# A change to a kernel

A Trainium2 kernel in raw Bass. Each change is traced through the code before it is run; then its result is given, and at the end why.

## The inputs

From the reference program:

~~~python
D_MODEL = 1024
BATCH = 1
SEQ = 256
DEPTH = 2
HEAD_DIM = 64
BLOCK = 128
LRU_WIDTH = D_MODEL // 2
LRU_BLOCKS = 8
LRU_BLOCK = LRU_WIDTH // LRU_BLOCKS
CONV_WIDTH = 4
LRU_C = 8.0
FOX_HEADS = (D_MODEL // 2) // HEAD_DIM
DIL_HEADS = (D_MODEL // 2) // HEAD_DIM
DIL_PATTERN = ((128, 1), (512, 4), (2048, 16))
SWA_Q_HEADS = (D_MODEL // 2) // HEAD_DIM
SWA_KV_HEADS = 2
SWA_WINDOW = 128
MEM_LEN = 256
XA_HEADS = 4
XA_HEAD_DIM = D_MODEL // XA_HEADS
D_FF = 4 * D_MODEL
ROPE_THETA = 10000.0
EPS = 1e-6
N_EVEN = (DEPTH + 1) // 2
N_ODD = DEPTH // 2
FOX_W = FOX_HEADS * HEAD_DIM
DIL_W = DIL_HEADS * HEAD_DIM
SWA_QW = SWA_Q_HEADS * HEAD_DIM
SWA_KW = SWA_KV_HEADS * HEAD_DIM
AB_IN = 2 * LRU_WIDTH + 3 * FOX_W + FOX_HEADS
AB_MIX = LRU_WIDTH + FOX_W
CD_IN = 3 * DIL_W + SWA_QW + 2 * SWA_KW
CD_MIX = DIL_W + SWA_QW
DEPTH_2 = 1
GRID_W = 64
N_Q_HEADS = 8
N_KV_HEADS = 2
ATTN_WIDTH = N_Q_HEADS * HEAD_DIM
KV_WIDTH = N_KV_HEADS * HEAD_DIM
Q_BLOCK = 128
DN_HEADS = 8
def setup_inputs(seed=0):
    out = dict(first_inputs(seed))
    for name, value in second_inputs(seed + 1).items():
        if name != "x":
            out[name + "_2"] = value
    return out
def setup_inputs(seed=0):
    import zlib
    import numpy as np
    out = dict(_drawn_inputs(seed))
    spreads = {}
    factors = {'lru_b_a': 8.0,
     'lru_b_i': 3.425,
     'cd_sink': 8.0,
     'xa_norm': 3.073,
     'b_ada_2': 5.005,
     'norm1_w_2': 3.358,
     'q_norm_w_2': 8.0,
     'k_norm_w_2': 8.0,
     'dn_norm_w_2': 7.719,
     'norm2_w_2': 3.332}
    for name, (base, spread) in spreads.items():
        noise = np.random.default_rng([zlib.crc32(name.encode()), seed]).standard_normal(out[name].shape)
        drawn = base * np.exp(spread * noise) if base else spread * noise
        out[name] = __import__('jax').numpy.asarray(drawn.astype(out[name].dtype))
    for name, factor in factors.items():
        out[name] = (out[name] * factor).astype(out[name].dtype)
    return out
~~~

## The kernel

This version passes the check below. Parts that the changes do not touch are left out, as marked.

~~~python
import math
from contextlib import ExitStack
import numpy as np
import concourse.bass as bass
from concourse import mybir
F32 = mybir.dt.float32
ALU = mybir.AluOpType
ACT = mybir.ActivationFunctionType
AX = mybir.AxisListType
P = 128
S = 256
D = 1024
DC = D // P
# ... lines 14 to 26 left out
COLS = {}
# ... lines 28 to 36 left out
CONS = {}
NCON = 0
for _name, _n in (("ones", P), ("eps", 1), ("ident", P), ("rot2", P),
# ... lines 40 to 44 left out
def constants():
    c = np.zeros((P, NCON), np.float32)
    def put(name, a):
        at, n = CONS[name]
        a = np.asarray(a, np.float32).reshape(a.shape[0], -1)
        c[:a.shape[0], at:at + n] = a
    i = np.arange(P)
    put("ident", np.eye(P))
    put("ones", np.ones((P, P)))
# ... lines 54 to 103 left out
    for layer in range(2):
# ... lines 105 to 133 left out
def program(nc, a, out, plan):
    ctx = ExitStack()
    with ctx:
        def sb(name, n):
            return ctx.enter_context(nc.sbuf_tensor(name, [P, n], F32))
        def sem(name):
            return ctx.enter_context(nc.semaphore(name))
# ... lines 141 to 145 left out
        pb = ctx.enter_context(nc.psum_tensor("pb", [P, 8, 512], F32))
        def view(t, at, *shape):
            v = t[:, at:at + math.prod(shape)]
# ... lines 149 to 153 left out
        def col(name, i=0, n=1):
            at = COLS[name][0] + i
            return cols[:, at:at + n]
        def con(name, *shape):
            return view(cons, CONS[name][0], *(shape or (CONS[name][1],)))
        ident, ones, eps = con("ident"), con("ones"), con("eps")
# ... lines 160 to 166 left out
        sq, epsm = view(arena, 8192, DC, S), view(more, 1152, P)
# ... lines 168 to 219 left out
        units = [(a["w_dense"][u], *size) for u, size in enumerate(plan[0])]
# ... lines 221 to 232 left out
        def slot_ap(u):
            w, nr, ncol = units[u]
            t, at = slot_at(slot_of[u])
            if u >= NDENSE:
                return t[:, at:at + UNIT]
            return t[:, at:at + (nr // P) * ncol].rearrange("p (c n) -> p c n", n=ncol)
# ... lines 239 to 246 left out
        filled = [sem(f"bank_filled{i}") for i in range(8)]
# ... lines 248 to 251 left out
        ws_ready, q_copied, q_ready = sem("weights_and_rows_summed"), sem("first_product_copied"), sem("quarters")
        norm_sq, h_ready = sem("norm_squares"), sem("h_ready")
        sum_ready, raw_ready = sem("squares_summed"), sem("raw_rows")
        mn_ready = sem("mem_normed")
        pads, uc_ready, gin_ready, gth_ready = sem("pads_zeroed"), sem("u_convolved"), sem("gelu_inner"), sem("gelu_tanh")
        hb_ready, ly_ready, la_ready = sem("half_biases"), sem("lru_exponent"), sem("lru_decay")
        lw_ready, lx_ready, lru_out = sem("lru_ratio"), sem("lru_root"), sem("lru_out")
        sp_abs, sp_exp, f_ready = sem("softplus_abs"), sem("softplus_exp"), sem("forget_cumulated")
        rot_ready = sem("rotated")
        mx_ready, p_ready, pn_ready, pt_ready = sem("row_max"), sem("probs_raw"), sem("probs_scaled"), sem("probs_turned")
        hid_ready = sem("mlp_squared")
        c_tanh, c_ready, ada_ready = sem("c_tanh"), sem("c_silu"), sem("modulation_rows_summed")
        cin_ready, cv_ready, cvt_ready, cvs_ready = sem("conv_in"), sem("convolved"), sem("conv_tanh"), sem("conv_silu")
        l2_sq, l2_ready = sem("head_squares"), sem("head_normed")
        ba_th, g_ready, gc_ready, gx_ready = sem("beta_tanh"), sem("log_decay"), sem("cumulated"), sem("decay_rate")
        dd_ready, dec_ready, er_ready = sem("decay_diff"), sem("decay_exp"), sem("decay_row_exp")
        kg_ready, kd_ready, ekd_ready, ekx_ready = sem("decayed_kq"), sem("decayed_k_rows"), sem("tile_decay"), sem("tile_exp")
        dn_ready, dzt_ready = sem("delta_gated"), sem("dz_tanh")
        mg_ready = sem("merged")
        rt_mx, rt_e, aff_ready = sem("router_max"), sem("router_exp"), sem("affinity")
        sel_ready, P_ready, PG_ready = sem("selection"), sem("one_hot"), sem("one_hot_gated")
        eth_ready, eg_ready, hg_ready = sem("expert_tanh"), sem("expert_gate"), sem("expert_hidden")
        fin_out = sem("result_chunks")
        dve_step, act_step = sem("dve_step"), sem("act_step")
        blocks_out, blocks_in, inv_out = sem("blocks_stored"), sem("blocks_loaded"), sem("inverses_stored")
        tc_in, tt_in, t64_in = sem("small_inverses_loaded"), sem("diagonals_loaded"), sem("wide_inverses_loaded")
        one_ready, tt_zero, t64_zero, solved = sem("identity"), sem("diagonals_zeroed"), sem("wide_zeroed"), sem("solved")
        inv_ready, s_zero = sem("head_roots_inverted"), sem("states_zeroed")
        blk_d, inv_d, invT_d = (nc.dram_tensor(name, (P, NB * NB), F32).ap() for name in ("blocks", "inverses", "inverses_turned"))
        block = ctx.enter_context(nc.Block())
        fillings = {}
        marks = [0] * 8
        taken = [0] * 8
        unit_read = {}
        STAGES = [("fox", 8), ("xa0", 4), ("dil", 8), ("swa", 8), ("xa1", 4), ("gqa", 8)]
        HEADS = dict(STAGES)
        FIRST_HEAD = {}
        for _s, _h in STAGES:
            FIRST_HEAD[_s] = sum(HEADS[s] for s in FIRST_HEAD)
        CAUSAL = {"fox": "m_fox", "dil": "m_dil", "swa": "m_swa"}
# ... lines 292 to 297 stand in the diff
        product_done, down_unit = {}, {}
        def wide_sum(k):
            return wsum[2][:, k, :] if k < 3 else rs[:, :]
        NORMS = ("ab", "mem", "xa0", "mlp0", "cd", "xa1", "mlp1", "final", "n1", "n2")
        SUMMED = ("mem", "xa0", "mlp0", "cd", "xa1", "mlp1", "final")
        FOLDED = ("mlp0", "cd", "mlp1")
        def raw(k):
            return (lru_w_, rtp)[k // 4][:, S * (k % 4):S * (k % 4) + S]
        PAIRS = [gq[:, 0:2, :], gq[:, 2:4, :], gk]
        QROOT, QINV = rtp[0:16, 512:768], rtp[0:16, 768:1024]
        def at_n(h):
            return 8 * (h % 2) + 2 * (h // 2)
        def rows_of(g, n=NB):
            return slice(n * g, n * g + n)
        def copied(eng, *names):
            for name in names:
                b, _, use = fillings[name]
                eng.wait_ge(freed[b], use)
        def outs(stage):
            step = 1 if stage in WIDE else 2
            return [f"o{FIRST_HEAD[stage] + h}" for h in range(0, HEADS[stage], step)]
        def second(d):
            return 1 - d
        def first(item):
            return FIRST_HEAD[item[0]] + 2 * item[1]
        def half(h):
            return slice(HD * (h % 2), HD * (h % 2) + HD)
        @block.tensor
        def _(pe):
            at, bank, hs = [0], [0], [0]
            def fill(name, b=None):
                if b is None:
                    b = bank[0]
                    bank[0] = (b + 1) % 4
                if taken[b]:
                    pe.wait_ge(freed[b], taken[b])
                taken[b] += 1
                fillings[name] = (b, None, taken[b])
                return pb[:, b, :]
            def mark(ins, name, complete=True, u=None):
                b, _, use = fillings[name]
                marks[b] += 1
                ins.then_inc(filled[b], 1)
                if complete:
                    fillings[name] = (b, marks[b], use)
                if u is not None:
                    unit_read[u] = (b, marks[b])
            def take():
                while at[0] in ada_units:
                    at[0] += 1
                u = at[0]
                at[0] += 1
                pe.wait_ge(loaded[slot_of[u]], 16 * nth[u])
                return slot_ap(u), u
            def mm(o, l, r, st, sp):
                return nc.tensor.matmul(o, l, r, start=st, stop=sp)
            def chunk_wait(signal):
# ... lines 355 to 377 stand in the diff
                mark(mm(ps[:, 0:S], ones, squares_[:, 0, :], True, True), f"norm_{tag}")
            def rows(tag, lhs, w, u, c0, n):
                for t in range(TT):
                    ps = fill(f"{tag}{t}")
                    for k in range(DC):
                        last = mm(ps[:, 0:n], (lhs(k) if callable(lhs) else lhs[:, k, :])[:, t * P:(t + 1) * P], w[:, k, c0:c0 + n],
                                  k == 0, k == DC - 1)
                    mark(last, f"{tag}{t}", u=u if t == TT - 1 else None)
            def twice(tag, w):
                for g in range(2):
                    ps = fill(f"{tag}{g}")
                    for k in range(DC):
                        last = mm(ps[:, 0:S], w[:, k, g * P:(g + 1) * P], hT[:, k, :], k == 0, k == DC - 1)
                    mark(last, f"{tag}{g}")
            def norm(tag, sq=sq):
                ps = fill(f"norm_{tag}")
                for c in range(DC):
                    pe.wait_ge(norm_sq, 8 * NORMS.index(tag) + c + 1)
                    last = mm(ps[:, 0:S], ones, sq[:, c, :], c == 0, c == DC - 1)
                mark(last, f"norm_{tag}")
            gate_unit = [None, None]
            def gates(n, part, parts, b=None):
                if part == 0:
                    if n % 2 == 0:
                        gate_unit[0] = take()
                    gate_unit[1] = fill(f"sg{n // 2}_{n % 2}", b)
                (w, u), ps = gate_unit
                for m in range(2 * DC * part // parts, 2 * DC * (part + 1) // parts):
                    j, k = divmod(m, DC)
                    c = 2 * (n % 2) + j
                    last = mm(ps[:, j * S:(j + 1) * S], w[:, k, c * P:(c + 1) * P], hT[:, k, :], k == 0, k == DC - 1)
                if part == parts - 1:
                    mark(last, f"sg{n // 2}_{n % 2}", u=u if n % 2 else None)
            proj = {}
            def open_projection(tag):
                proj["w"] = [take(), take()]
                proj["tag"] = tag
                proj["banks"] = [fill(f"{tag}{b // 2}_{b % 2}", b) for b in range(4)]
            def project(k, half_=None, first=False, final=False):
                for c in range(DC) if half_ is None else range(4 * half_, 4 * half_ + 4):
                    w, u = proj["w"][c // 4]
                    last = nc.tensor.matmul(proj["banks"][c // 2][:, (c % 2) * S:(c % 2 + 1) * S],
                                            w[:, k, (c % 4) * P:(c % 4 + 1) * P], yT[:, k, :],
                                            start=first and c % 2 == 0, stop=final, skip_group_check=True)
                    if final and c % 2:
                        mark(last, f"{proj['tag']}{c // 4}_{c % 4 // 2}", u=u if c % 4 == 3 else None)
            def between_fox(h, part):
# ... lines 425 to 428 left out
                elif h < 6:
                    copied(pe, f"o{2 * (h - 4)}")
                    project(h, part)
                elif h + part == 7:
# ... lines 433 to 444 left out
            def paired(items, ready, between):
                def scores(item):
                    stage, p = item
                    if p == 0:
                        ready[stage]()
# ... lines 450 to 489 left out
                for i, item in enumerate(items):
# ... lines 491 to 498 left out
            def attention(stage, ready, between=None):
# ... lines 500 to 509 left out
                def scores(h):
                    n = h0 + h
                    ps = fill(f"s{n}", 4 + n % 2)
                    for qb in range(2):
                        ops = operands(h)
                        for j, (q, k) in enumerate(ops):
# ... lines 516 to 539 left out
                ready()
# ... lines 541 to 591 left out
            def combine(e):
                copied(pe, f"dn{e}", f"pg{e}")
                for c in range(2):
                    for q in range(4):
                        last = nc.tensor.matmul(pb[:, 4 + q, c * S:(c + 1) * S], yq[quad(q), e % 2, c * P:(c + 1) * P],
# ... lines 597 to 602 left out
            ready = chunk_wait(h_ready)
            ps = fill("ab_f")
            for k in range(DC):
                ready(k)
                last = mm(ps[0:8, 0:S], w_f[:, k, :], hT[:, k, :], k == 0, k == DC - 1)
            mark(last, "ab_f")
            columns("ab_u", hT)
            columns("ab_gate", hT)
# ... lines 611 to 618 left out
            columns("ab_q", hT)
            columns("ab_k", hT)
# ... lines 621 to 629 left out
            project(7, final=True)
            def cross(layer):
                columns(f"xk{layer}_0_", raw, ready=lambda k: pe.wait_ge(mn_ready, 9 * layer + k + 1), banks=(5, 6))
                norm_of_sum(f"xa{layer}")
                columns(f"xk{layer}_1_", raw)
                for i in range(2):
                    w, u = take()
                    rows(f"xv{layer}_{i}_", raw, w, u, 0, 512)
                ready = chunk_wait(h_ready)
                columns(f"xq{layer}_0_", hT, ready=ready)
                columns(f"xq{layer}_1_", hT)
                open_projection(f"xo{layer}_")
                stage = f"xa{layer}"
                attention(stage, lambda: copied(
                    pe, *(f"x{t}{layer}_{i}_{j}" for t in "qkv" for i in range(2) for j in range(2))),
                    lambda h, part: between_cross(stage, h, part))
                project(5)
                copied(pe, *outs(stage))
                project(6)
                project(7, final=True)
            def modulation(i):
                pe.wait_ge(ada_ready, i + 1)
                ps = fill(f"ada{i}", 4)
                for f in range(4):
                    last = mm(ps[:, f:f + 1], ada_acc[:, i % 4, f * P:(f + 1) * P], ones[:, 0:1], True, True)
                mark(last, f"ada{i}")
            def mlp(layer):
                raw_columns(f"up{layer}_0_", f"mlp{layer}")
                ready = chunk_wait(h_ready)
                for i in range(8):
                    if i:
                        columns(f"up{layer}_{i}_", hT, ready=ready if i == 1 else None)
                    if i in ADA_TURN:
                        modulation(6 * layer + ADA_TURN.index(i))
                for i in range(8):
                    side_, g = divmod(i, 4)
                    if g == 0:
                        pq = [fill(f"pq{layer}_{side_}_{j}", 4 * side_ + j) for j in range(4)]
                    w, u = take()
                    down_unit[layer, i] = u
                    h = hid[:, 8 * g:8 * g + 8, :]
                    rows_ = {"11": lambda k: h[:, k, TOK[0]], "12": lambda k: h[:, 4 + k, TOK[0]], "22": lambda k: h[:, 4 + k, TOK[1]]}
                    rows_ |= {f"s{j + 1}": lambda k, j=j: hsum[j][:, k, :] for j in range(4)}
                    cols_ = {"11": lambda k: w[:, k, FEAT[0]], "21": lambda k: w[:, 4 + k, FEAT[0]], "22": lambda k: w[:, 4 + k, FEAT[1]],
# ... lines 674 to 682 stand in the diff
                            if side_ == 0 and n < 2 and k % 2 == 0:
                                pe.wait_ge(hid_ready, 16 * layer + 4 * g + 2 * n + k // 2 + 1)
# ... lines 685 to 700 stand in the diff
            mlp(0)
            ready = chunk_wait(h_ready)
            def turned(*rs):
                for r in rs:
                    copied(pe, *(("cd_qc0", "cd_qc1", "cd_kc0", "cd_kc1", "cd_qd0", "cd_qd1")[r:r + 1]
                                 or ("cd_kd0", "cd_kd1")))
                    ps = fill(f"rot{r}")
                    mark(mm(ps, con("rot1"), zr[:, 2 * r:2 * r + 2, :], True, True), f"rot{r}")
            raw_columns("cd_qc", "cd")
            columns("cd_kc", hT, ready=ready)
            turned(0, 1)
            w, u = take()
            rows("cd_vc", hT, w, u, 0, 512)
            turned(2, 3)
            columns("cd_qd", hT)
            w, u = take()
            twice("cd_kd", w)
            turned(4, 5)
            rows("cd_vd", hT, w, u, 2 * P, P)
            turned(6)
            def dil_ready():
                copied(pe, "cd_vc0", "cd_vc1")
                pe.wait_ge(rot_ready, 4)
            def swa_ready():
                copied(pe, "cd_vd0", "cd_vd1")
                pe.wait_ge(rot_ready, 7)
            open_projection("cdo")
            paired(CD, {"dil": dil_ready, "swa": swa_ready}, between_cd)
            copied(pe, *outs("swa"))
            project(7, final=True)
            cross(1)
            mlp(1)
            sums = [fill("norm_final"), fill("norm_n1")]
            pe.wait_ge(sum_ready, SUMMED.index("final") + 1)
            mm(sums[0][:, 0:S], ones, sq[:, 0, :], True, False)
# ... lines 736 to 744 stand in the diff
                for k in range(DC):
                    if t == 0:
                        ready(k)
                    last = mm(ps[:, 32 * t:32 * t + 32], hT[:, k, t * P:(t + 1) * P], w_ba[:, k, :], k == 0, k == DC - 1)
            mark(last, "ba")
            columns("dk", hT)
            columns("dq", hT)
            columns("aq", hT)
            pe.wait_ge(g_ready, 1)
            ps = fill("gc")
            for t in range(TT):
                for d in range(2):
                    mm(ps[:, 16 * t + 8 * d:16 * t + 8 * d + 8], cum[:, d, :], gl[:, t, 8 * d:8 * d + 8], True, True)
                last = mm(ps[:, 32 + 16 * t:48 + 16 * t], ones, gl[:, t, :], True, True)
            mark(last, "gc")
            def head_sums(tag, chunks, b=None):
                ps = fill(f"{tag}_sum", b)
                for i, (c, sq_, count) in enumerate(chunks):
                    pe.wait_ge(l2_sq, count)
                    last = mm(ps[0:16, 0:S], ehd[:, c, :], sq_, i == 0, i == len(chunks) - 1)
                mark(last, f"{tag}_sum")
            def head_spread(tag, order, inverse, count, b=None):
                pe.wait_ge(inv_ready, count)
                for r in order:
                    ps = fill(f"{tag}{r}", None if b is None else b + r)
                    for j in range(2):
                        c = 2 * (2 * r + j)
                        for i in range(2):
                            last = mm(ps[half(i), j * S:(j + 1) * S], ident[0:16, c + i:c + i + 1].broadcast_to([16, HD]),
                                      inverse, True, True)
                    mark(last, f"{tag}{r}")
            head_sums("l2", [(4 + c, sqk[:, c, :], 1 + c // 2) for c in range(4)]
                      + [(c, sqk[:, 4 + c, :], 3 + c // 2) for c in range(4)])
            w, u = take()
            twice("ak", w)
            head_spread("l2", (2, 3, 0, 1), rs[0:16, :], 1)
# ... lines 781 to 797 left out
            for i, tag in enumerate(("dv", "dz")):
# ... lines 799 to 829 left out
            def one(b, rows_, at, n, l, r):
                return mm(pb[rows_, b, at:at + n], l, r, True, True)
# ... lines 832 to 949 left out
            columns("wo0_", sga, ready=lambda k: pe.wait_ge(mg_ready, k // 2 + 1))
            columns("wo1_", sga)
            norm("n2")
            ready = chunk_wait(h_ready)
            ps = fill("router")
            for k in range(DC):
                ready(k)
# ... lines 957 to 999 left out
        def full(eng, name):
            b, m, _ = fillings[name]
            eng.wait_ge(filled[b], m)
            return pb[:, b, :], freed[b]
# ... lines 1004 to 1008 left out
        def _(sp):
# ... lines 1010 to 1034 left out
            for u in range(len(units)):
                w, nr, ncol = units[u]
                t, at = slot_at(slot_of[u])
# ... lines 1038 to 1051 left out
                elif before is not None:
                    b, m = unit_read[before]
                    sp.wait_ge(filled[b], m)
                n = nr // P * ncol
                sp.dma_start(t[:, at:at + n], w[:, 0:n]).then_inc(loaded[slot_of[u]], 16)
# ... lines 1057 to 1066 left out
        def _(pool):
# ... lines 1068 to 1071 left out
            for c in range(DC):
                nc.gpsimd.tensor_scalar(raw(c), memT[:, c, :], col("mem_norm1", c), None, ALU.mult).then_inc(mn_ready, 1)
# ... lines 1074 to 1078 left out
            pool.wait_ge(filled[b], m)
# ... lines 1080 to 1107 left out
        def _(act):
# ... lines 1109 to 1111 left out
            def link(ins):
                steps[0] += 1
                ins.then_inc(act_step, 1)
                act.wait_ge(act_step, steps[0])
# ... lines 1116 to 1118 left out
            def squares(src, names=None, signal=None, base=0, dst=sq):
                for c in range(DC):
                    if names is not None:
                        copied(act, names[c])
                    if signal is not None:
                        act.wait_ge(signal, base + c + 1)
                    fn(dst[:, c, :], src[:, c, :], ACT.Square).then_inc(norm_sq, 1)
            def pair_squares(tag):
                for i in range(4):
                    copied(act, f"{tag}{i // 2}_{i % 2}")
                    fn(sq[:, 2 * i:2 * i + 2, :], xT[:, 2 * i:2 * i + 2, :], ACT.Square).then_inc(norm_sq, 2)
            def root(tag):
                ps, free = full(act, f"norm_{tag}")
                fn(rt[:, :], ps[:, 0:S], ACT.Sqrt, scale=1.0 / D, bias=eps).then_inc(free, 1)
                if tag in ("xa0", "cd", "xa1"):
                    fn(warm, eps, ACT.Exp)
            shifted = [0]
            def shift(at):
                for c in range(DC):
                    shifted[0] += 1
                    act.wait_ge(hs_ready, shifted[0])
                    fn(hT[:, c, :], hT[:, c, :], ACT.Identity, bias=modc[:, at + c:at + c + 1]).then_inc(h_ready, 1)
# ... lines 1141 to 1147 left out
            def paired(items, out_of, more_=None):
# ... lines 1149 to 1163 left out
                for i, item in enumerate(items):
# ... lines 1165 to 1171 left out
            def attention(stage, out_of):
# ... lines 1173 to 1183 left out
                for h in range(heads):
# ... lines 1185 to 1189 left out
                    elif h % 2:
# ... lines 1191 to 1220 left out
            fn(l_r, l_r, ACT.Tanh).then_inc(la_ready, 1)
            copy("ab_q1", qT[:, 2:4, :], pairs, 0.125)
            act.wait_ge(lw_ready, 1)
            fn(l_r, l_r, ACT.Sqrt, scale=0.5).then_inc(lx_ready, 1)
            fn(warm, eps, ACT.Exp)
            for i in range(2):
                copy(f"ab_k{i}", kT[:, 2 * i:2 * i + 2, :], pairs)
            for t in range(TT):
                copy(f"ab_v{t}", vt[:, t, 0:512])
            def mem_squares(i):
                if i in (1, 2):
                    act.wait_ge(mem_in, 16)
                    c = 4 * i - 4
                    fn(hT[:, c:c + 4, :], memT[:, c:c + 4, :], ACT.Square).then_inc(norm_sq, 4)
            paired(FOX, lambda c: yT[:, 4 + c, :], mem_squares)
            def cross(layer, added):
                if layer == 0:
                    root("mem")
                pair_squares(added)
                for j in range(2):
                    copy(f"xk{layer}_0_{j}", kT[:, 2 * j:2 * j + 2, :], pairs)
                root(f"xa{layer}")
                for j in range(2):
                    copy(f"xk{layer}_1_{j}", kT[:, 4 + 2 * j:6 + 2 * j, :], pairs)
                for i in range(2):
                    for t in range(TT):
                        copy(f"xv{layer}_{i}_{t}", vt[:, t, 512 * i:512 * (i + 1)])
                for i in range(4):
                    copy(f"xq{layer}_{i // 2}_{i % 2}", qT[:, 2 * i:2 * i + 2, :], pairs, 1.0 / 16)
                attention(f"xa{layer}", None)
            def mlp(layer):
                pair_squares(f"xo{layer}_")
                root(f"mlp{layer}")
                for n in range(16):
                    copied(act, f"up{layer}_{n // 2}_{n % 2}")
                    fn(hid[:, 2 * n:2 * n + 2, :], pairs(hrelu[:, n % 2, :]), ACT.Square).then_inc(hid_ready, 1)
# ... lines 1257 to 1265 stand in the diff
                        else:
                            fn(sq[:, c, :], xT[:, c, :], ACT.Square)
                            fn(raw(c), xT[:, c, :], ACT.Square, scale=col("final_norm", c)).then_inc(norm_sq, 2)
            cross(0, "abo")
            mlp(0)
            root("cd")
            for i in range(2):
                copy(f"cd_kc{i}", zr[:, 4 + 2 * i:6 + 2 * i, :], pairs)
            for t in range(TT):
                copy(f"cd_vc{t}", vt[:, t, 0:512])
            for i in range(2):
                copy(f"cd_qd{i}", zr[:, 8 + 2 * i:10 + 2 * i, :], pairs, 0.125)
            for g in range(2):
                copy(f"cd_kd{g}", zr[:, 12 + g, :], lambda ps: ps[:, 0:S])
            for t in range(TT):
                copy(f"cd_vd{t}", vt[:, t, 512:640], lambda ps: ps[:, 0:P])
            paired(CD, lambda c: yT[:, c, :])
            cross(1, "cdo")
            mlp(1)
            ps, free = full(act, "norm_n1")
            fn(rt[:, :], ps[:, 0:S], ACT.Sqrt, scale=1.0 / D, bias=eps2).then_inc(free, 1)
            ps, free = full(act, "norm_final")
            fn(raw(1), ps[:, 0:S], ACT.Sqrt, scale=1.0 / D, bias=eps).then_inc(free, 1)
            shift(0)
            def head_squares(dst, src_):
                fn(dst, src_, ACT.Square).then_inc(l2_sq, 1)
            def head_root(tag, dst, scale):
                ps, free = full(act, f"{tag}_sum")
                fn(dst, ps[0:16, 0:S], ACT.Sqrt, scale=scale, bias=eps[0:16, :]).then_inc(free, 1)
            def silu_tanh(g):
                act.wait_ge(cv_ready, 4 * (g + 1))
                fn(cth, cv[:, (4, 0, 8)[g]:(4, 0, 8)[g] + 4, :], ACT.Tanh, scale=0.5).then_inc(cvt_ready, 1)
            ps, _ = full(act, "ba")
            fn(beta, ps[:, 0:64].rearrange("p (t n) -> p t n", t=2)[:, :, 0:NE], ACT.Tanh, scale=0.5).then_inc(ba_th, 1)
            act.wait_ge(pads, 2)
            for i in range(2):
# ... lines 1302 to 1403 left out
        def _(dve):
            V = nc.vector
            steps = [0]
            def link(ins):
                steps[0] += 1
                ins.then_inc(dve_step, 1)
                dve.wait_ge(dve_step, steps[0])
# ... lines 1411 to 1425 left out
            def add(tag, gain=None):
                for i in range(4):
# ... lines 1428 to 1430 left out
                    if gain is not None:
                        copied(dve, name)
                        for c in (2 * i, 2 * i + 1):
                            V.tensor_scalar(raw(c), xT[:, c, :], gain(c), None, ALU.mult).then_inc(raw_ready, 1)
            def sum_pairs(tag):
                base = 8 * NORMS.index(tag)
                for i in range(1, 4):
                    dve.wait_ge(norm_sq, base + 2 * i + 2)
                    link(V.tensor_tensor(sq[:, 0:2, :], sq[:, 0:2, :], sq[:, 2 * i:2 * i + 2, :], ALU.add))
                V.tensor_tensor(sq[:, 0, :], sq[:, 0, :], sq[:, 1, :], ALU.add).then_inc(sum_ready, 1)
# ... lines 1441 to 1507 left out
            V.memset(epsm, EPS)
# ... lines 1509 to 1558 left out
            def sum_memory():
                dve.wait_ge(norm_sq, 8 * NORMS.index("mem") + 8)
# ... lines 1561 to 1565 left out
            for c in range(DC):
                V.scalar_tensor_tensor(raw(c), memT[:, c, :], col("mem_norm0", c), rs[:, :], ALU.mult, ALU.mult).then_inc(mn_ready, 1)
# ... lines 1568 to 1570 left out
            def cross(layer):
                sum_pairs(f"xa{layer}")
                norm(f"xa{layer}", lambda c: col(f"xa_norm{layer}", c))
                attention(f"xa{layer}")
                add(f"xo{layer}_", lambda c: col(f"mlp_norm{layer}", c))
            def weigh_modulation(i, k):
                u = [v for v in ada_units if ada_units[v] == i][0]
                w, acc = slot_ap(u)[:, k, :], ada_acc[:, i % 4, :]
                if k == 0:
                    if i == 0:
                        dve.wait_ge(c_ready, 1)
                    dve.wait_ge(loaded[slot_of[u]], 16 * nth[u])
                    link(V.tensor_scalar(acc, w, csil[:, 0:1], None, ALU.mult))
                    return
                ins = V.scalar_tensor_tensor(acc, w, csil[:, k:k + 1], acc, ALU.mult, ALU.add)
                if k < DC - 1:
                    link(ins)
                else:
                    ins.then_inc(ada_ready, 1)
            def modulated(i):
                ps, free = full(dve, f"ada{i}")
                V.tensor_tensor(modc[:, 4 * i:4 * i + 4], ps[:, 0:4], col("b_ada", 4 * i, 4), ALU.add).then_inc(free, 1)
            def mlp(layer, gain=None):
                sum_pairs(f"mlp{layer}")
                norm(f"mlp{layer}", lambda c: col(f"mlp_norm{layer}", c))
                for n in range(16):
                    if n >= 2:
                        dve.wait_ge(hid_ready, 16 * layer + n - 1)
                    ps, free = full(dve, f"up{layer}_{n // 2}_{n % 2}")
                    if n < 2:
                        V.scalar_tensor_tensor(pairs(hrelu[:, n, :]), pairs(ps), 0.0, by_rstd(2), ALU.max, ALU.mult
                                               ).then_inc(free, 1)
                    else:
                        V.tensor_scalar(hrelu[:, n % 2, :], ps, 0.0, None, ALU.max).then_inc(free, 1)
                    for j in range(6):
                        if ADA_DONE[j] == n:
# ... lines 1607 to 1616 stand in the diff
                    V.tensor_tensor(gg, g1s, col("final_norm", 0, 8), ALU.mult)
                prepare(layer, 2)
                prepare(layer, 3)
                prepare(layer, 4)
# ... lines 1621 to 1628 stand in the diff
                    ps, free = full(dve, name)
                    V.tensor_tensor(xT[:, c, :], xT[:, c, :], ps[:, 0:S], ALU.add).then_inc(free, 1)
# ... lines 1631 to 1640 stand in the diff
                step = 8 * (8 * layer + i)
                def used(n):
                    if i:
                        b, m = product_done[layer, i - 1, n]
                        dve.wait_ge(filled[b], m)
                def combine(o, x, y, op, last=True):
                    ins = V.tensor_tensor(o, x, y, op)
                    if last:
                        ins.then_inc(ws_ready, 1)
                if i == 0:
                    dve.wait_ge(hid_ready, 16 * (layer + 1))
                dve.wait_ge(loaded[slot_of[u]], 16 * nth[u])
                w11, w12, w21, w22 = (w[:, HALF[a_], FEAT[b_]] for a_ in range(2) for b_ in range(2))
                h11, h12, h21, h22 = (h[:, HALF[b_], TOK[a_]] for a_ in range(2) for b_ in range(2))
                used(2)
                combine(wsum[0], w12, w11, ALU.subtract)
                combine(hsum[0], h21, h22, ALU.add)
                used(3)
                dve.wait_ge(ws_ready, step + 2)
                combine(wsum[1], w22, wsum[0], ALU.subtract)
                combine(hsum[1], hsum[0], h11, ALU.subtract)
                used(4)
                dve.wait_ge(ws_ready, step + 4)
                combine(wsum[2], wsum[1][:, 0:3, :], w21[:, 0:3, :], ALU.subtract, False)
                combine(wide_sum(3), wsum[1][:, 3, :], w21[:, 3, :], ALU.subtract)
                used(5)
                combine(hsum[2], h11, h21, ALU.subtract)
                combine(w12, w22, w12, ALU.subtract)
                used(6)
                combine(hsum[3], h12, hsum[1], ALU.subtract)
            def collect(layer, i):
                banks = [fillings[f"pq{layer}_{i}_{j}"][0] for j in range(4)]
                ps = [pb[:, b, :] for b in banks]
                def product(n):
                    b, m = product_done[layer, 4 * i + 3, n]
# ... lines 1676 to 1704 stand in the diff
            def rotate(name, z, dst, cs, sn, ta, tb):
                ps, free = full(dve, name)
                both = lambda t: con(t).unsqueeze(1).broadcast_to([P, 2, S])
                V.tensor_tensor(ta, z, both(cs), ALU.mult)
                V.tensor_tensor(tb, pairs(ps), both(sn), ALU.mult).then_inc(free, 1)
                copied(dve, name)
                V.tensor_tensor(dst, ta, tb, ALU.add).then_inc(rot_ready, 1)
            cross(0)
            mlp(0, lambda c: col("cd_norm", c))
            add_square(DC - 1)
            norm("cd", lambda c: col("cd_norm", c))
            for i in range(2):
                ps, free = full(dve, f"cd_qc{i}")
                V.scalar_tensor_tensor(zr[:, 2 * i:2 * i + 2, :], pairs(ps), 0.125, by_rstd(2), ALU.mult, ALU.mult
                                       ).then_inc(free, 1)
            dsts = [qT[:, 0:2, :], qT[:, 2:4, :], kT[:, 0:2, :], kT[:, 2:4, :], qT[:, 4:6, :], qT[:, 6:8, :], kT[:, 4:6, :]]
            for r in range(7):
                if r:
                    dve.wait_ge(rot_ready, r)
                rotate(f"rot{r}", zr[:, 2 * r:2 * r + 2, :], dsts[r], "cos1", "sin1", ra, rb)
            paired(CD)
            add("cdo")
            cross(1)
            mlp(1)
            copied(dve, "norm_n1")
            link(V.reciprocal(rs[:, :], rt[:, :]))
            for c in range(DC):
                V.scalar_tensor_tensor(hT[:, c, :], xT[:, c, :], gg[:, c:c + 1], rs[:, :], ALU.mult, ALU.mult).then_inc(hs_ready, 1)
            copied(dve, "norm_final")
            V.memset(cp[:, :, 0:2], 0.0)
            V.memset(cp[:, :, 2 + S:4 + S], 0.0).then_inc(pads, 1)
            dve.wait_ge(hs_ready, 8)
            link(V.reciprocal(rs[:, :], raw(1)))
            for c in range(DC):
                V.scalar_tensor_tensor(xT[:, c, :], xT[:, c, :], col("final_norm", c), rs[:, :], ALU.mult, ALU.mult)
            def convolve(c):
# ... lines 1741 to 1966 left out
def kernel(**inputs):
# ... lines 1968 to 1989 left out
    for i, w in enumerate((a["lru_w_a"][0], a["lru_w_i"][0])):
# ... lines 1991 to 2018 left out
    for u, (w, r0, nr, c0, ncol) in enumerate(units):
# ... lines 2020 to 2029 left out
~~~

## The check

Each version is built for the chip and then run in the instruction-level simulator with its race detector on. The run must end, and the outputs must be finite and agree with the reference within bounds. A version can fail by a data race, a semaphore race, a deadlock, NaN or inf, wrong values, a read of memory that it has not written, or a refusal by the build. The simulator fills memory that was never written with NaN and refuses most reads of bytes that still belong to an earlier tile. The race detector takes semaphore waits and drains, with what follows from them, as order. Queue order serves between TensorE's matmuls and transposes, except in the row-tile case below; on another engine it does not order a compute instruction's write after an earlier compute instruction's read, whatever the distance. It also counts as data races, when nothing orders them, two engines on one PSUM bank and 32-partition quadrant, reads included; two matmuls from different row tiles of one tiling mode into one bank and quadrant; and two Pool instructions in which different Q7 cores both read or both write the same 16 partitions, the cores being counted from each operand's start partition. A wait on an engine's compute instruction covers its earlier compute instructions. Most reads of SBUF or PSUM bytes last written under another tensor's name are refused, padding included.

## Change 1, to the kernel above

~~~diff
--- before.py
+++ after.py
@@ -292,6 +292,7 @@
         FOX = [("fox", p) for p in range(4)]
         CD = [(stage, p) for stage in ("dil", "swa") for p in range(4)]
         WIDE = ("xa0", "xa1")
+        FINISHED = (0, 1, 2, 3, 6, 7, 4, 5)
         HALF = (slice(0, 4), slice(4, 8))
         TOK = (slice(0, P), slice(P, S))
         FEAT = (slice(0, S), slice(S, 2 * S))
@@ -355,23 +356,24 @@
                 base = hs[0]
                 hs[0] += 8
                 return lambda k: pe.wait_ge(signal, base + k + 1)
-            def columns(tag, rhs, kc=DC, ready=None, middle=None, banks=(None, None)):
+            def columns(tag, rhs, kc=DC, ready=None, middle=None, banks=(None, None), order=None):
                 w, u = take()
                 nt = w.shape[2] // P
                 for b in range(0, nt, 2):
                     ps = fill(f"{tag}{b // 2}", banks[b // 2])
                     for j in range(2):
-                        for k in range(kc):
+                        for i, k in enumerate(order or range(kc)):
                             if ready is not None and b == 0 and j == 0:
-                                ready(k)
+                                ready(i)
                             last = mm(ps[:, j * S:(j + 1) * S], w[:, k, (b + j) * P:(b + j + 1) * P],
-                                      rhs(k) if callable(rhs) else rhs[:, k, :], k == 0, k == kc - 1)
+                                      rhs(k) if callable(rhs) else rhs[:, k, :], i == 0, i == kc - 1)
                     mark(last, f"{tag}{b // 2}", u=u if b + 2 >= nt else None)
                     if b == 0 and middle is not None:
                         norm_of_sum(middle)
             def raw_columns(tag, norm_tag):
                 base = 8 * FOLDED.index(norm_tag)
-                columns(tag, raw, ready=lambda k: pe.wait_ge(raw_ready, base + k + 1), middle=norm_tag)
+                columns(tag, raw, ready=lambda i: pe.wait_ge(raw_ready, base + i + 1), middle=norm_tag,
+                        order=FINISHED if norm_tag == "cd" else None)
             def norm_of_sum(tag, squares_=sq, b=None):
                 ps = fill(f"norm_{tag}", b)
                 pe.wait_ge(sum_ready, SUMMED.index(tag) + 1)
@@ -674,9 +676,11 @@
                              "t1": lambda k: wsum[0][:, k, :], "t2": lambda k: wsum[1][:, k, :], "t3": lambda k: w[:, k, FEAT[1]],
                              "t4": wide_sum}
                     step = 8 * (8 * layer + i)
-                    for n, (j, l, r, needs) in enumerate((((0, 0), "11", "11", 0), ((0, 1), "12", "21", 0), ((1, 1), "s1", "t1", 2),
-                                                          ((2, 0), "s2", "t2", 4), ((1, 0), "22", "t4", 5), ((2, 1), "s3", "t3", 7),
-                                                          ((3, 0), "s4", "22", 8))):
+                    products = (((0, 0), "11", "11", 0), ((0, 1), "12", "21", 0), ((1, 1), "s1", "t1", 2),
+                                ((2, 0), "s2", "t2", 4), ((1, 0), "22", "t4", 5), ((2, 1), "s3", "t3", 7), ((3, 0), "s4", "22", 8))
+                    order = (0, 2, 3, 4, 5, 6, 1) if g == 3 else range(7)
+                    for n in order:
+                        j, l, r, needs = products[n]
                         if needs:
                             pe.wait_ge(ws_ready, step + needs)
                         for k in range(4):
@@ -685,16 +689,16 @@
                             last = nc.tensor.matmul(pq[j[0]][:, FEAT[j[1]]], rows_[l](k), cols_[r](k),
                                                     start=g == 0 and k == 0 and n in (0, 2, 3, 6), stop=g == 3 and k == 3,
                                                     skip_group_check=True)
-                        if n >= 2 or (n == 1 and g == 3):
-                            mark(last, f"pq{layer}_{side_}_{j[0]}", g == 3, u if n == 6 else None)
+                        if n >= 2 or g == 3:
+                            mark(last, f"pq{layer}_{side_}_{j[0]}", g == 3, u if n == order[-1] else None)
                             product_done[layer, i, n] = (pq_bank := fillings[f"pq{layer}_{side_}_{j[0]}"][0], marks[pq_bank])
                     if i == 0:
                         modulation(6 * layer + 5)
                     if i in (5, 7):
-                        for f in range(4):
+                        for f in (2, 3, 0, 1):
                             ps = fill(f"dn{layer}_{i // 4 - (i == 5)}_{f}", f)
                             for t in range(TT):
-                                pe.wait_ge(q_ready, 8 * layer + 4 * (i == 7) + (1, 2, 4, 3)[2 * (f // 2) + t])
+                                pe.wait_ge(q_ready, 8 * layer + 4 * (i == 7) + (4, 1, 3, 2)[2 * (f // 2) + t])
                                 last = nc.tensor.transpose(ps[:, TOK[t]], quarters[2 * t + f // 2][:, (f % 2) * P:(f % 2 + 1) * P], ident)
                             mark(last, f"dn{layer}_{i // 4 - (i == 5)}_{f}")
             cross(0)
@@ -736,9 +740,9 @@
             mm(sums[1][:, 0:S], ones, raw(0), True, False)
             mm(sums[1][:, 0:S], epsm, sq[:, 0, :], False, False)
             pe.wait_ge(norm_sq, 8 * NORMS.index("final") + 16)
-            mm(sums[1][:, 0:S], ones, raw(7), False, False)
-            mark(mm(sums[1][:, 0:S], epsm, sq[:, 7, :], False, True), "norm_n1")
-            mark(mm(sums[0][:, 0:S], ones, sq[:, 7, :], False, True), "norm_final")
+            mm(sums[1][:, 0:S], ones, raw(FINISHED[7]), False, False)
+            mark(mm(sums[1][:, 0:S], epsm, sq[:, FINISHED[7], :], False, True), "norm_n1")
+            mark(mm(sums[0][:, 0:S], ones, sq[:, FINISHED[7], :], False, True), "norm_final")
             ready = chunk_wait(h_ready)
             ps = fill("ba")
             for t in range(TT):
@@ -1257,9 +1261,11 @@
                 for i in range(2):
                     if i:
                         copied(act, *(f"dn{layer}_0_{f}" for f in range(4)))
-                    ps, _ = full(act, f"pq{layer}_{i}_0")
+                    b, m = product_done[layer, 4 * i + 3, 0]
+                    act.wait_ge(filled[b], m)
+                    ps = pb[:, b, :]
                     fn(quarters[0], ps[:, FEAT[0]], ACT.Copy).then_inc(q_copied, 1)
-                    for c in range(4 * i, 4 * i + 4):
+                    for c in FINISHED[4 * i:4 * i + 4]:
                         copied(act, f"dn{layer}_{c // 4}_{c % 4}")
                         if layer == 0:
                             fn(sq[:, c, :], xT[:, c, :], ACT.Square).then_inc(norm_sq, 1)
@@ -1607,10 +1613,10 @@
                             modulated(6 * layer + j)
                     for o in range(3 * n, 3 * n + 3):
                         weigh_modulation(6 * layer + o // 8, o % 8)
+                modulated(6 * layer + 4)
                 prepare(layer, 0)
+                modulated(6 * layer + 5)
                 prepare(layer, 1)
-                modulated(6 * layer + 4)
-                modulated(6 * layer + 5)
                 if layer:
                     copied(dve, *(f"ada{i}" for i in range(12)))
                     link(V.scalar_tensor_tensor(g1s, modc[:, 8:16], 1.0, col("norm1", 0, 8), ALU.add, ALU.mult))
@@ -1621,8 +1627,8 @@
                 collect(layer, 0)
                 prepare(layer, 5)
                 prepare(layer, 6)
-                for c in range(DC):
-                    if c == 4:
+                for at, c in enumerate(FINISHED):
+                    if at == 4:
                         prepare(layer, 7)
                         collect(layer, 1)
                     name = f"dn{layer}_{c // 4}_{c % 4}"
@@ -1631,10 +1637,10 @@
                     if gain is not None:
                         copied(dve, name)
                         V.tensor_scalar(raw(c), xT[:, c, :], gain(c), None, ALU.mult).then_inc(raw_ready, 1)
-                        if c > 1:
-                            add_square(c - 1)
-                    elif c > 1:
-                        add_both(c - 1)
+                        if at > 1:
+                            add_square(at - 1)
+                    elif at > 1:
+                        add_both(at - 1)
             def prepare(layer, i):
                 u, g = down_unit[layer, i], i % 4
                 w, h = slot_ap(u), hid[:, 8 * g:8 * g + 8, :]
@@ -1676,29 +1682,33 @@
                     dve.wait_ge(filled[b], m)
                 c11, c12, c21, c22 = quarters
                 dve.wait_ge(q_copied, 2 * layer + i + 1)
+                product(3)
+                link(V.tensor_tensor(c12, c11, ps[2][:, FEAT[0]], ALU.add))
                 product(5)
-                link(V.tensor_tensor(c12, c11, ps[2][:, FEAT[0]], ALU.add))
-                V.tensor_tensor(c11, c11, ps[0][:, FEAT[1]], ALU.add).then_inc(q_ready, 1)
                 link(V.tensor_tensor(c22, c12, ps[2][:, FEAT[1]], ALU.add))
                 link(V.tensor_tensor(c12, c12, ps[1][:, FEAT[1]], ALU.add))
                 V.tensor_tensor(c21, c22, ps[1][:, FEAT[0]], ALU.subtract).then_inc(q_ready, 1)
                 V.tensor_tensor(c22, c22, ps[1][:, FEAT[1]], ALU.add).then_inc(q_ready, 1)
                 product(6)
                 V.tensor_tensor(c12, c12, ps[3][:, FEAT[0]], ALU.add).then_inc(q_ready, 1)
+                product(1)
+                V.tensor_tensor(c11, c11, ps[0][:, FEAT[1]], ALU.add).then_inc(q_ready, 1)
                 for j, b in enumerate(banks):
                     V.memset(spare[:, j:j + 1], 0.0).then_inc(freed[b], 1)
-            def add_both(c):
-                dve.wait_ge(norm_sq, 8 * NORMS.index("final") + 2 * c + 2)
+            def add_both(at):
+                c = FINISHED[at]
+                dve.wait_ge(norm_sq, 8 * NORMS.index("final") + 2 * at + 2)
                 for first_, other in ((sq[:, 0, :], sq[:, c, :]), (raw(0), raw(c))):
                     ins = V.tensor_tensor(first_, first_, other, ALU.add)
-                    if c < DC - 2:
+                    if at < DC - 2:
                         link(ins)
-                if c == DC - 2:
+                if at == DC - 2:
                     ins.then_inc(sum_ready, 1)
-            def add_square(c):
-                dve.wait_ge(norm_sq, 8 * NORMS.index("cd") + c + 1)
+            def add_square(at):
+                c = FINISHED[at]
+                dve.wait_ge(norm_sq, 8 * NORMS.index("cd") + at + 1)
                 ins = V.tensor_tensor(sq[:, 0, :], sq[:, 0, :], sq[:, c, :], ALU.add)
-                if c < DC - 1:
+                if at < DC - 1:
                     link(ins)
                 else:
                     ins.then_inc(sum_ready, 1)
~~~

### Trace

1. The hunks in order.
   - A tuple `FINISHED = (0,1,2,3,6,7,4,5)` is added.
   - `columns` gains `order`. `raw_columns` passes `FINISHED` for "cd", which touches `raw_ready` counts and the start/stop flags.
   - The down-projection products run as `(0,2,3,4,5,6,1)` when `g == 3`. The marks, `unit_read` and `product_done` on the pq banks follow, and n = 0 is now marked there.
   - The transposes run f = 2, 3, 0, 1 with `q_ready` thresholds `(4,1,3,2)`.
   - The final norms use chunk `FINISHED[7]`.
   - ScalarE waits for product 0 instead of the whole of `pq{layer}_{i}_0`, and walks chunks by `FINISHED`.
   - VectorE's `modulated(4)` and `modulated(5)` move around `prepare` 0 and 1.
   - The chunk loop, `add_square` and `add_both` index by position.
   - `collect` waits per product, with `c11` finished last.

2. `columns`: does any chunk start or stop wrongly? With `order`, i = 0 is chunk 0 (start), i = 4 is chunk 6, and i = 7 is chunk 5 (stop). `ready(i)` waits for `base + i + 1`. VectorE increments `raw_ready` once per trip of `enumerate(FINISHED)`, so the fifth increment belongs to chunk 6, which is what the wait at i = 4 needs. For "mlp0" and "mlp1", `order` is None and `add` runs in natural order. The accumulated set of chunks is unchanged.

3. Product order at g = 3.
   - Starts need `g == 0`, so none is issued here.
   - The `needs` values run 0, 2, 4, 5, 7, 8 and then 0 for n = 1, so no later wait asks for less in a way that matters.
   - `hid_ready` for n = 1 was already met.
   - `unit_read[u]` moves to n = 1, the last one issued. The Trainium skill's TensorE page says matmuls complete in program order, so a DMA refill of the slot still waits for every TensorE read of the unit.

4. Which banks do the products write? The first index of each entry is the pq bank:
   - n = 0 → (0,0) and n = 1 → (0,1), both in pq 0.
   - n = 2 → (1,1) and n = 4 → (1,0), both in pq 1.
   - n = 3 → (2,0) and n = 5 → (2,1), both in pq 2.
   - n = 6 → pq 3.

   For side 0 these are banks 0 to 3; for side 1 they are banks 4 to 7, from `4 * side_ + j`. A bank is 512 fp32 columns, so FEAT[0] and FEAT[1] are two halves of one bank.

5. ScalarE's read for layer 0, i = 0 of its loop. It takes `b, m = product_done[layer, 4 * i + 3, 0]`, so product 0 of unit 3, then `act.wait_ge(filled[b], m)` and `fn(quarters[0], ps[:, FEAT[0]], ACT.Copy)`. The values in FEAT[0] of bank 0 are final at that mark. But TensorE still has product 1 of unit 3 to issue, into FEAT[1] of the same bank 0, on all 128 partitions. Can something hold that product until the copy is done?

6. TensorE's waits between products 0 and 1 of unit 3 are `pe.wait_ge(ws_ready, step + needs)` for n = 2 to 6, with step = 24. Product 1 has needs = 0, and its `hid_ready` wait is already met. Those `ws_ready` increments come from VectorE's `prepare(layer, 3)`. That block waits on `hid_ready`, `loaded`, `ws_ready` and `filled` of unit 2's products, and on no `q_copied`. The only printed wait on `q_copied` in this stretch is in `collect`, after `prepare(layer, 4)`. ScalarE's `freed` increment does not come with the copy either: it increments `q_copied` only, and no `fill` stands between the products. So nothing orders the copy before product 1.

7. The opposite order: does the copy wait for product 1? The removed line `ps, _ = full(act, ...)` waited for the pq0 filling's last mark, which used to be n = 1, after which pq 0 received no more writes. The new wait stops at n = 0. Neither direction is ordered. The Trainium skill's PSUM page says a TensorE write and a ScalarE read in one bank and quadrant collide even at disjoint columns. The check counts that as a data race.

8. `collect`'s reads, asked the same way. After `product(3)`, `ps[2][:, FEAT[0]]` is read; product 5 writes FEAT[1] of the same bank.
   - In `collect(layer, 0)`, `prepare(layer, 4)` has already waited `used(5)` and `used(6)` on unit 3, so product 5 is complete.
   - In `collect(layer, 1)`, `prepare(layer, 7)` waited only for unit 6. Product 5 of unit 7 can therefore be writing bank 6 while VectorE reads it, a second race of the same kind.
   - pq 1 closes: products 2 and 4 both precede 5.
   - pq 0's other half waits for `product(1)`.

9. `q_ready` values. The increments come in the order c21 = 1, c22 = 2, c12 = 3, c11 = 4. The transpose reads `quarters[2 * t + f // 2]`: f//2 = 0 reads c11 (4) and c21 (1); f//2 = 1 reads c12 (3) and c22 (2). The tuple `(4, 1, 3, 2)` matches.

10. `modulated` moves: can there be a deadlock? `modulated(5)` needs ada5, which TensorE produces after unit 0's products. Those need `prepare(layer, 0)`, which now stands before it on VectorE. Bank 4 is released by `modulated(4)`, earlier still. No cycle appears.

11. Chunk sums. `add_square(at)` for at = 1..7 covers 1, 2, 3, 6, 7, 4, 5 and waits `at + 1`, matching ScalarE's order. `add_both` covers at = 1..6, and TensorE adds chunk 5 itself. All eight chunks are counted once. Where `raw` and `quarters` lie in memory stands in left-out lines.

12. Weighing. Values, counts and flags come out right. The first fault met is the copy of step 5 against product 1 of unit 3 in layer 0, bank 0, unordered on every schedule; the bank 6 pair of step 8 follows later. The race detector is expected to report a PSUM data race between ScalarE's read and TensorE's write.

Verdict before the run: it fails with a data race (chance of passing: 4 in 100).

### Result

The version failed with a data race.

~~~text
PsumBankConflict: PSUM bank conflict (core 0): PE WRITE(pb) and the earlier Activation READ(pb) both use PSUM bank 0, partitions 0-31, and nothing orders them: the earlier instruction is Activation instruction #129 and engine PE is only synchronized with Activation instructions through #128.
Prior Instruction I-6636 : ACT Activation wait:S[bank_filled0]>=14 out=[dt.float32@more_set:[[1280, 128], [1, 256]]] in=[dt.float32@pb_set:[[4096, 128], [1, 256]], 0, 1, 0] func=ActivationFunctionType.Copy  update:S[first_product_copied]++1
Current Instruction I-1309 :  PE Matmult wait:S[mlp_squared]>=15 out=[dt.float32@pb_set+256:[[4096, 128], [1, 256]]] in=[dt.float32@ring_set+10240:[[24576, 128], [1, 256]], dt.float32@arena_set+7168:[[13104, 128], [1, 128]]] start_tensor_calc=False stop_tensor_calc=False tile_size=(128, 128) tile_position=(0, 0) 
~~~

## Trying a fix

Steps 5 to 7 found this fault: the ScalarE read counting `first_product_copied` in bank 0 is the copy, and `pb_set+256` with `mlp_squared` >= 15 is product 1 of unit 3. Product 1 must wait for that copy. Step 8's bank 6 pair needs `product(5)` first.

~~~diff
--- before.py
+++ after.py
@@ -682,4 +682,6 @@
                     for n in order:
                         j, l, r, needs = products[n]
+                        if g == 3 and n == 1:
+                            pe.wait_ge(q_copied, 2 * layer + side_ + 1)
                         if needs:
                             pe.wait_ge(ws_ready, step + needs)
@@ -1683,7 +1685,6 @@
                 c11, c12, c21, c22 = quarters
                 dve.wait_ge(q_copied, 2 * layer + i + 1)
-                product(3)
+                product(5)
                 link(V.tensor_tensor(c12, c11, ps[2][:, FEAT[0]], ALU.add))
-                product(5)
                 link(V.tensor_tensor(c22, c12, ps[2][:, FEAT[1]], ALU.add))
                 link(V.tensor_tensor(c12, c12, ps[1][:, FEAT[1]], ALU.add))
~~~

Both shared banks are now ordered: the copy precedes product 1, and VectorE reads pq 2 after its last write. The added wait cannot close a cycle, since each copy needs only product 0 and, on side 1, chunks whose transposes were issued after unit 5. The counts 1 to 4 match the order of copies. Product 1 stays last and `c11` finishes last. Memory aliases in left-out lines are the remaining risk. Chance of passing: 89 in 100.

The patched version passed the check.

The pass confirms that with the wait on `q_copied` before product 1 and `product(5)` before the first read of `ps[2]`, the check finds no race and no deadlock; the patched version was not run on a chip. No run tested the second hunk alone. The patch cures the fault. It gives up product 1's overlap with the copy and, in `collect(layer, 1)`, the early add after `product(3)`.

## Why change 1 failed

The rule is the check's: two engines on one PSUM bank and quadrant race where nothing orders them, and the message shows that different columns do not exempt them. In the kernel before the change, `full(act, ...)` waited for the mark of n = 1, the last write to pq 0.

A chip could be harmed too: the PSUM page measures collisions for a TensorE write with a ScalarE read at disjoint columns. Whether these two would overlap in time on a chip is not run.

The trace in hindsight. Steps 5 to 7 decided it. Step 8's second race, of product 5 of unit 7 against the read of `ps[2]`, follows from the printed lines but is not run alone; the patched version lacks it, since `product(5)` again stands before both reads of `ps[2]`. The pass of the patched version also supports steps 2, 9, 10 and 11, whose lines it keeps; step 11 left the placement of `raw` and `quarters` to left-out lines. One detail of step 6 is false: `prepare(layer, 3)` does not wait on `hid_ready`, since that wait stands under `if i == 0`. The step's conclusion does not rest on it.

To carry over. When a reader's wait is moved from a PSUM bank's last mark to an earlier product, list every later matmul into that bank and the quadrants that the read touches, other columns included. For each one, find the wait that holds it behind the read or that holds the read behind it, as `prepare(layer, 4)` does for product 5 of unit 3 in step 8.
